# A change to a kernel

A Trainium2 kernel in Tile. Each change is traced through the code before it is run; then its result is given, and at the end why.

## The inputs

From the reference program:

~~~python
D_MODEL = 1024
BATCH = 1
SEQ = 512
DEPTH = 2
N_A_LAYERS = DEPTH // 2
N_B_LAYERS = DEPTH - N_A_LAYERS
LRU_WIDTH = D_MODEL * 3 // 2
LRU_BLOCKS = 16
LRU_BLOCK_W = LRU_WIDTH // LRU_BLOCKS
CONV_WIDTH = 4
LRU_C = 8.0
N_Q_HEADS = 16
N_KV_HEADS = 2
GROUP = N_Q_HEADS // N_KV_HEADS
HEAD_DIM = 64
ATT_WIDTH = N_Q_HEADS * HEAD_DIM
WINDOW = 128
BLOCK = 128
EPS = 1e-6
DEPTH_2 = 1
H_NSA = 4
H_DIL = 6
H_SB = 6
DIL_PAIRS = ((128, 1), (512, 4), (2048, 16))
N_DIL_GROUPS = len(DIL_PAIRS)
H_PER_DIL = H_DIL // N_DIL_GROUPS
CMP_LEN = 32
CMP_STRIDE = 16
CMP_HIDDEN = 128
SEL_BLOCK = 64
SEL_TOPK = 16
WIN_NSA = 512
Q_BLOCK = 128
D_FF = 4 * D_MODEL
N_SOFTMAX_HEADS = H_NSA + H_DIL
RMS_EPS = 1e-6
NEG_INF = -1e30
FORCE_BONUS = 1e4
NSA_Q_W = H_NSA * HEAD_DIM
NSA_KV_W = 6 * HEAD_DIM
NSA_GATE_W = 3 * H_NSA
DIL_W = 3 * H_DIL * HEAD_DIM
SB_W = 3 * H_SB * HEAD_DIM
D_PROJ = NSA_Q_W + NSA_KV_W + NSA_GATE_W + DIL_W + SB_W
D_CAT = (H_NSA + H_PER_DIL + H_SB) * HEAD_DIM
def setup_inputs(seed=0):
    out = dict(first_inputs(seed))
    for name, value in second_inputs(seed + 1).items():
        if name != "x":
            out[name + "_2"] = value
    return out
def setup_inputs(seed=0):
    import zlib
    import numpy as np
    out = dict(_drawn_inputs(seed))
    spreads = {}
    factors = {'a_norm_g': 4.885,
     'a_gate_r_b': 8.0,
     'a_gate_i_b': 8.0,
     'kv_norm_g': 8.0,
     'k_norm_g': 8.0,
     'b_norm_g': 8.0,
     'q_norm_g': 8.0,
     'sinks': 27.627,
     'norm_mix_2': 18.774,
     'norm_mlp_2': 27.88,
     'qk_gain_nsa_2': 40.587,
     'qk_gain_dil_2': 53.004,
     'cmp_pe_2': 24.816}
    for name, (base, spread) in spreads.items():
        noise = np.random.default_rng([zlib.crc32(name.encode()), seed]).standard_normal(out[name].shape)
        drawn = base * np.exp(spread * noise) if base else spread * noise
        out[name] = jnp.asarray(drawn.astype(out[name].dtype))
    for name, factor in factors.items():
        out[name] = (out[name] * factor).astype(out[name].dtype)
    return out
~~~

## The kernel

This version passes the check below. Parts that the changes do not touch are left out, as marked.

~~~python
from contextlib import ExitStack
from itertools import cycle
import numpy as np
import concourse.bass as bass
import concourse.tile as tile
from concourse import mybir
F32 = mybir.dt.float32
F32R = mybir.dt.float32r
I32 = mybir.dt.int32
AF = mybir.ActivationFunctionType
OP = mybir.AluOpType
AX = mybir.AxisListType
P = 128
S = 512
D = 1024
KT = D // P
NB = S // P
EPS = 1e-6
FAR = 1e32
BIG = 3e38
SL_B = [float(np.float32(2.0 ** (-8.0 * (h + 1) / 16))) for h in range(16)]
SL_2 = [float(np.float32(2.0 ** (-8.0 * (i + 1) / 10))) for i in range(10)]
SL_DIL = SL_2[:6]
SL_NSA = SL_2[6:]
LN2_HI = 0.693359375
LN2_LO = -2.12194440e-4
ORDER = mybir.DependencyInfo(mybir.DependencyClass.NoSync, mybir.DependencyReason.DATA)
HI = 0
POOL_FROM = (0, 0)
YS = 4
RL, HB, WD, ZB, SP_ = 3, 14, 8, 8, 12
POOL_S = [(), (), (), (0, 1, 2, 3)]
POOL_D = [(1, 3), (1, 3), (1, 3), (1, 3)]
NI = 0
WB = 6
A8, C4, RW, PB, YB = 4, 5, 5, 6, 3
R = [1.0, 6.0, 0.713, 4.0, 4.0, 6.0, 4.0, 2.0, 2.4, 4.0, 0.65, 4.0]
class Program:
    def __init__(self, ctx, tc, d):
        self.ctx, self.tc, self.nc, self.d = ctx, tc, tc.nc, d
        pool = lambda name, bufs: ctx.enter_context(tc.tile_pool(name=name, bufs=bufs))
        self.const = pool("const", 1)
        self.xp = pool("xres", 1)
        self.xh = pool("xhl", 2)
        self.wr = pool("wraw", 2)
        self.ws = pool("wsplit", WB)
        self.sm = pool("small", 40)
        self.psum = ctx.enter_context(tc.tile_pool(name="psum", bufs=1, space=bass.MemoryType.PSUM))
        self.flip = 0
        self.role = {}
    def phase(self, name, **roles):
        ph = ExitStack()
        self.tp = ph.enter_context(self.tc.tile_pool(name=name, bufs=1))
        self.roles(**roles)
        return ph
    def roles(self, **roles):
        for k, v in roles.items():
            self.role[k] = self.role[v] if v in self.role else cycle(v)
    def ps(self, role):
        tag = "b" + next(self.role[role])
        return self.psum.tile([P, 512], F32, name="ps_" + role, tag=tag, bufs=1)
    def small(self, n, name="c"):
        if name in ("nry", "r64", "rh"):
            return self.sm.tile([P, 8], F32, name=name, tag=name, bufs=2)[:, :n]
        if name in ("cms", "cry", "crt"):
            return self.sm.tile([P, 8], F32, name=name, tag=name, bufs=1)[:, :n]
        if name[:2] in ("ms", "hr", "nr", "nv"):
            return self.sm.tile([P, 32], F32, name=name, tag="sd", bufs=6)[:, :n]
        w = 8 if n <= 8 else 32
        return self.sm.tile([P, w], F32, name=name, tag=f"s{w}", bufs=30 if w == 8 else 4)[:, :n]
    def tmp(self, shape, tag, bufs, dt=F32, name=None):
        return self.tp.tile(shape, dt, name=name or tag, tag=tag, bufs=bufs)
    def nat(self, shape=(P, 512), dt=F32):
        return self.tmp(list(shape), "nat", self.nats, dt)
    def evac(self, out, in_):
        self.flip ^= 1
        if self.flip:
            self.nc.scalar.activation(out, in_, AF.Copy)
        else:
            self.nc.vector.tensor_copy(out, in_)
    def split(self, hi, lo, src, pool=False):
        self.nc.scalar.activation(hi, src, AF.Copy)
        self.low(lo, src, hi, pool)
    def low(self, lo, src, hi, pool):
        eng = self.nc.gpsimd if pool else self.nc.vector
        eng.tensor_tensor(lo, src, hi.bitcast(F32), OP.subtract)
    def rsqrt(self, v, n, name="rs"):
        nc = self.nc
        y = self.small(n, name + "y")
        t = self.small(n, name + "t")
        nc.vector.tensor_scalar(y.bitcast(I32), v.bitcast(I32), -0.5, 1597463007.0, OP.mult, OP.add)
        for _ in range(3):
            nc.vector.scalar_tensor_tensor(t, y, -0.5, y, OP.mult, OP.mult)
            nc.vector.tensor_tensor(t, t, v, OP.mult)
            nc.vector.scalar_tensor_tensor(y, t, 1.5, y, OP.add, OP.mult)
        return y
    def wchunk(self, src, n, kper, per, gains=None):
        nc = self.nc
        raw = self.wr.tile([P, 1024], F32, name="raw", tag="raw")
        nc.sync.dma_start(raw[:, :kper * n], src)
        out = []
        for k0 in range(0, kper, per):
            ks = range(k0, min(k0 + per, kper))
            m = len(ks) * n
            hi = self.ws.tile([P, 512], F32R, name="whi", tag="whi")[:, :m]
            lo = self.ws.tile([P, 512], F32R, name="wlo", tag="wlo")[:, :m]
            src_ = raw[:, k0 * n:k0 * n + m]
            nc.scalar.activation(hi, src_, AF.Copy)
            self.low(lo, src_, hi, self.pool_low)
            out.append((ks, hi.rearrange("p (k n) -> p k n", n=n), lo.rearrange("p (k n) -> p k n", n=n)))
        return out
    def linear(self, src, kt, n, xs, token_major, banks, kper=2):
        nc = self.nc
        nb = NB if token_major else n // P
        for c in range(kt // kper):
            for ks, hi, lo in self.wchunk(src[c], n, kper, 2 if n <= 256 else 1):
                for b in range(nb):
                    if c == 0 and ks[0] == 0:
                        banks.append(self.ps("d"))
                    for j in range(len(ks)):
                        k = c * kper + ks[j]
                        xhi, xlo = xs(k)
                        first, last = k == 0, k == kt - 1
                        m = slice(b * P, (b + 1) * P)
                        if token_major:
                            out = banks[b][:, :n]
                            nc.tensor.matmul(out, lhsT=xhi[:, m], rhs=hi[:, j], start=first, stop=False)
                            nc.tensor.matmul(out, lhsT=xhi[:, m], rhs=lo[:, j], start=False, stop=False)
                            nc.tensor.matmul(out, lhsT=xlo[:, m], rhs=hi[:, j], start=False, stop=last)
                        else:
                            nc.tensor.matmul(banks[b], lhsT=hi[:, j, m], rhs=xhi, start=first, stop=False)
                            nc.tensor.matmul(banks[b], lhsT=hi[:, j, m], rhs=xlo, start=False, stop=False)
                            nc.tensor.matmul(banks[b], lhsT=lo[:, j, m], rhs=xhi, start=False, stop=last)
                    yield
    def linear2(self, src, xs, outs, cls=False):
        nc = self.nc
        banks = []
        for c in range(2):
            for ks, hi, lo in self.wchunk(src[c], 256, 4, 2):
                for b in range(NB):
# ... lines 141 to 144 left out
                    for j in range(2):
                        k = 4 * c + ks[j]
                        xhi, xlo = xs(k)
                        for i, (a_, b_) in enumerate(((xhi, hi), (xhi, lo), (xlo, hi))):
                            mm = nc.tensor.matmul(out, lhsT=a_[:, t], rhs=b_[:, j], start=k == 0 and i == 0 and b % 2 == 0,
                                                  stop=k == KT - 1 and i == 2 and b % 2 == 1)
                            if k == 0 and i == 0:
                                if b % 2 == 0:
                                    opener = mm.ins
                                else:
                                    self.tc.add_manual_dep(mm.ins, opener.name, ORDER, reason="opens the bank")
                    yield
        outs += [banks[b // 2][:, b % 2 * 256:b % 2 * 256 + 256] for b in range(NB)]
    def run(self, *gens):
        for _ in self.mix(*gens):
            pass
    def mix(self, *gens):
        live = [list(g) + [0.0] if isinstance(g, tuple) else [g, 1.0, 0.0] for g in gens]
        while live:
            for item in list(live):
                item[2] += item[1]
                while item[2] >= 1.0 - 1e-9:
                    item[2] -= 1.0
                    try:
                        next(item[0])
                    except StopIteration:
                        live.remove(item)
                        break
            yield
    def setup(self):
        nc, d, const = self.nc, self.d, self.const
        t = lambda name, shape, dt=F32: const.tile(shape, dt, name=name)
        self.x = [self.xp.tile([P, S], F32, name=f"x{k}") for k in range(KT)]
        self.gains = t("gains", [P, 5, KT])
        self.ident = t("ident", [P, P])
        self.apar = t("apar", [P, 8, 12])
        self.ones = t("ones", [P, 1])
        self.fac = t("fac", [P, 32])
        nc.scalar.dma_start(self.gains, d["gains"])
        nc.vector.memset(self.ones, 1.0)
        self.load_x = True
    def warm(self):
        nc = self.nc
        z = self.tmp([P, 512], "tmp", 6)
        nc.vector.memset(z, 0.0)
        ps = self.ps("d")
        for i in range(4):
            nc.tensor.matmul(ps, lhsT=z[:, :P], rhs=z, start=i == 0, stop=i == 3)
    def prep(self, gain):
        self.x2 = [None, None]
        self.ready = {}
        self.x_gain = gain
    def early(self, n):
        for k in range(n):
            self.xs(k)
            yield
    def xs(self, k):
        nc = self.nc
        if k not in self.ready:
            if self.x2[k // 4] is None:
                self.x2[k // 4] = self.xh.tile([P, 4, 2, S], F32R, name="xhl", tag="xhl")
# ... lines 206 to 215 left out
        return self.ready[k]
    def stats(self, bank, sq_tile, rows=True, cls=False):
        nc = self.nc
        acc = []
# ... lines 220 to 250 left out
    def add_residual(self, banks, m0):
        for j, b in enumerate(banks):
            self.nc.vector.tensor_tensor(self.x[m0 + j], b, self.x[m0 + j], OP.add)
    def lam_const(self):
# ... lines 255 to 257 left out
        c = lambda name: self.const.tile([P, n], F32, name=name)
        z, q, r, p, w, u = (c(f"lam{i}") for i in range(6))
        qi = self.const.tile([P, n], I32, name="lamqi")
# ... lines 261 to 293 left out
    def layer_a(self):
        nc, d = self.nc, self.d
        self.pool_low = False
        with self.phase("a", d="012345", t="67"):
# ... lines 298 to 329 left out
            def gate(g):
                gt = []
                yield from self.linear(d["a_w_in"][2 * g + 1], KT, 384, self.xs, False, gt)
                out = []
                for j in range(3):
                    gn = tmp()
                    nc.vector.tensor_tensor(gn, gt[j], self.rb, OP.mult)
                    gg = t("gg", 6)
                    nc.scalar.activation(gg, gn, AF.Tanh, scale=0.5)
                    nc.vector.scalar_tensor_tensor(gg, gg, 1.0, gn, OP.add, OP.mult)
                    out.append(gg)
                st[g].append(out)
            def recur(g):
# ... lines 343 to 369 left out
                if g == 3:
                    y.append(self.xh.tile([P, 4, 2, S], F32R, name="y3", tag="xhl"))
# ... lines 372 to 413 left out
    def urgent(self):
        return self.tc.high_priority(HI)
    def take(self, banks, n):
        out = []
        with self.urgent():
            for t in range(NB):
                r = self.tmp([P, 256], "raw", self.raws) if n <= 256 else self.nat()
                self.evac(r[:, :n], banks[t][:, :n])
                out.append(r)
        return out
    def flip_in(self, src, n, role="t"):
        ps = self.ps(role)
        for i in range(n):
            self.nc.tensor.transpose(ps[:, i * P:(i + 1) * P], src(i), self.ident)
        return ps
    def stack(self, src, heads, dst, ts):
        src = src.rearrange("p (h e) -> p h e", h=heads)
        for h0 in range(0, heads, 4):
            s = self.tmp([P, 4, 2, 64], self.stk, self.stks, F32R, "stk")
            self.split(s[:, :, 0], s[:, :, 1], src[:, h0:h0 + 4], True)
            yield
            ps = self.flip_in(lambda i: s[:, i].rearrange("p c e -> p (c e)").bitcast(F32), 4)
            self.evac(dst[:, h0:h0 + 4, ts], ps.rearrange("p (h t) -> p h t", h=4))
        yield
    def double(self, src, heads, dst, ts):
        nc = self.nc
        s = self.tmp([P, heads, 2, 2, 64], self.stk, self.stks, F32R, "stk")
        v = src.unsqueeze(2).to_broadcast([P, heads, 2, 64])
        self.split(s[:, :, 0], s[:, :, 1], v)
        yield
        ps = self.flip_in(lambda i: s[:, i // 2, i % 2].rearrange("p u e -> p (u e)").bitcast(F32), 2 * heads)
        self.evac(dst[:, :, :, ts], ps[:, :2 * heads * P].rearrange("p (h c t) -> p h c t", h=heads, c=2))
        yield
    def softmax(self, p, sc, tab, slope, neg, den):
        nc = self.nc
        nc.vector.tensor_tensor_reduce(p, sc, tab, slope, BIG, OP.add, OP.min, neg)
        nc.scalar.activation(p, p, AF.Exp, bias=neg, scale=-1.0, accum_out=den)
    def acc(self, group, out, lhsT, rhs, last=False):
        mm = self.nc.tensor.matmul(out, lhsT=lhsT, rhs=rhs, start=not group, stop=last)
        for m in group if last else group[:1]:
            self.tc.add_manual_dep(mm.ins, m.name, ORDER, reason="one group per bank")
        group.append(mm.ins)
    def ptile(self):
        return self.tmp([P, self.pw], "p", self.pbs)
    def turned2(self, blocks):
        n = len(blocks) * P
        ps = self.flip_in(lambda i: blocks[i], len(blocks), "s")
        hi, lo = self.tmp([P, 512], "pt", 4, F32R, "pth"), self.tmp([P, 512], "pt", 4, F32R, "ptl")
        self.split(hi[:, :n], lo[:, :n], ps[:, :n])
        return hi, lo
    def vsplit(self, dst, src, heads, scale):
        v = src.rearrange("p (h e) -> p h e", h=heads)
        self.nc.scalar.activation(dst[:, :, 0:64], v, AF.Copy, scale=scale)
        self.nc.vector.scalar_tensor_tensor(dst[:, :, 64:128], v, scale, dst[:, :, 0:64].bitcast(F32), OP.mult, OP.subtract)
    def fold(self, out, o, n, j):
        if n == 512:
            for c in (0, 256):
                self.fold(out[:, c:c + 256], o[:, c:c + 256], 256, j)
            return
        a_, b_ = slice(64 * j, 64 * j + 64), slice(64 - 64 * j, 128 - 64 * j)
        t = self.tmp([P, 256], "fold", 2)
        tv = t if len(o.shape) == 2 else t.rearrange("p (a q) -> p a q", a=o.shape[1])
        ov = out if len(o.shape) == 2 else out.rearrange("p (a q) -> p a q", a=o.shape[1])
        self.nc.scalar.activation(tv[a_], o[b_], AF.Copy)
        self.nc.vector.tensor_tensor(ov[a_], o[a_], tv[a_], OP.add)
    def pipeline(self, units):
        depth = max(len(u) for u in units)
        for i in range(len(units) + depth - 1):
            for j in range(depth):
                if 0 <= i - j < len(units) and j < len(units[i - j]):
                    units[i - j][j]()
            yield
    @staticmethod
    def idle(n):
        for _ in range(n):
            yield
    @staticmethod
    def seq(*gs):
        for g in gs:
            yield from g
# ... lines 494 to 502 left out
            def consts():
                yield from self.idle(3)
                nc.sync.dma_start(self.rows, d["rows"].partition_broadcast(P))
                nc.sync.dma_start(self.fac, d["fac"])
                nc.sync.dma_start(near, d["near"])
                yield from self.idle(6)
                nc.vector.tensor_scalar(nsink, self.rows[:, 512:528], -1.0, None, OP.mult)
                nc.vector.tensor_tensor(gqk, self.rows[:, 0:64], self.rows[:, 64:128], OP.mult)
                yield from self.idle(5)
                nc.vector.tensor_scalar(self.rb, self.rb, 0.5, None, OP.mult)
# ... lines 513 to 517 left out
            def q_chunk(c, half):
                banks = []
                yield from self.linear2(d["b_w_q"][2 * c + half], self.xs, banks)
                if half == 0:
                    q[c] = big("q").rearrange("p a b s -> p (a b) s")
                raws = self.take(banks, 256)
                banks.clear()
                yield
                self.head_norm(raws, 4, self.fac[:, 8 * c + 4 * half:8 * c + 4 * half + 4])
                yield
                for t in range(NB):
                    yield from self.stack(raws[t], 4, q[c][:, 4 * half:4 * half + 4], slice(t * P, (t + 1) * P))
# ... lines 530 to 532 left out
                def xk(k):
                    t = x2[k // 4]
                    if k not in done:
                        done[k] = t[:, k % 4, 0], t[:, k % 4, 1]
                        g = self.gains[:, 1, k:k + 1]
                        nc.scalar.activation(done[k][0], self.x[k], AF.Copy, scale=g)
                        nc.vector.scalar_tensor_tensor(done[k][1], self.x[k], g, done[k][0].bitcast(F32), OP.mult, OP.subtract)
                    return done[k]
# ... lines 541 to 568 left out
            def attend(c):
                y[c] = big("y")
                units = []
                for hp in range(4):
                    ctx = {}
                    for b in range(NB):
                        units.append(unit(c, hp, b, ctx))
                yield from self.pipeline(units)
# ... lines 577 to 600 left out
                def s1b():
                    p, den = u["p"], u["den"]
                    nc.vector.reciprocal(den, den)
                    if c == 1 and (hp, b) >= POOL_FROM:
                        nc.gpsimd.tensor_tensor(p[:, :, :n], p[:, :, :n], den.unsqueeze(2).to_broadcast([P, 2, n]), OP.mult)
                        return
                    for j in range(2):
                        nc.vector.tensor_scalar(p[:, j, :n], p[:, j, :n], den[:, j:j + 1], None, OP.mult)
                def s2():
                    u["pt"] = self.turned2([u["p"][:, j, i * P:(i + 1) * P] for i in range(nk) for j in range(2)])
# ... lines 611 to 627 left out
                def s4():
                    if b == NB - 1 and (c, hp) in ready:
                        finish()
                    elif b == NB - 1:
                        late[c, hp] = finish
                def finish():
                    g = gate[c, hp]
                    nc.vector.tensor_tensor(g, g, ctx["y"], OP.mult)
                    self.split(y[c][:, hp, 0], y[c][:, hp, 1], g, True)
# ... lines 637 to 655 left out
    def switch(self, order):
        self.roles(d=order)
        return
        yield
    @staticmethod
    def head(gen, n):
        for _ in range(n):
            try:
                next(gen)
            except StopIteration:
                return
            yield
    def mixers(self):
        nc, d = self.nc, self.d
        self.pool_low, self.nats, self.pbs, self.stks, self.raws, self.pw, self.stk = True, 3, PB, 3, RW, 512, "nat"
        with self.phase("c", d="01", s="234", t="5", o="67"):
# ... lines 672 to 704 left out
            def stick_chunk(p):
                banks = []
                yield from self.linear(d["w_sqk"][p], KT, 256, self.xs, False, banks, kper=4)
                dst = tk["s", p] = qkt("sqk") if p else first
                for i in range(2):
                    r = self.nat()
                    nc.vector.tensor_tensor(r, banks[i], self.rb, OP.mult)
                    self.split(dst[:, i, 0], dst[:, i, 1], r, True)
                    yield
# ... lines 714 to 736 left out
            def v_chunk(g, dsts, off=0):
                banks = []
                yield from self.linear2(d["w_g"][g], self.xs, banks, cls=off > 0)
                tiles = dsts()
                for b in range(NB):
                    for i in range(2):
                        self.vsplit(tiles[i][:, b], banks[b][:, i * P:i * P + P], 2, self.rstd[:, off + b:off + b + 1])
                    yield
            def stick_v():
                for i in (1, 2):
                    vst[i] = c4("vst", [P, NB, 2, P])
                return vst[1], vst[2]
            def dil_v():
                for i in ("d1", "d2"):
                    vst[i] = c4("vd", [P, NB, 2, P])
                return vst["d1"], vst["d2"]
            def q_chunk():
                banks = []
                yield from self.linear2(d["w_g"][0], self.xs, banks)
                tk["nq"] = a8("nq", [P, 4, S])
                raws = self.take(banks, 256)
                banks.clear()
                yield
                self.head_norm(raws, 4, self.fac[:, 16:20])
                yield
                for b in range(NB):
                    yield from self.stack(raws[b], 4, tk["nq"], slice(b * P, (b + 1) * P))
# ... lines 764 to 779 left out
            def dil_chunk(g, name, gains, fac, off):
# ... lines 781 to 788 left out
                for b in range(NB):
# ... lines 790 to 795 left out
                    yield
            def scores(out, q, k, rows, qs, ks):
                for i, (a_, b_) in enumerate(((0, 0), (0, 1), (1, 0))):
                    nc.tensor.matmul(out, lhsT=q[rows, a_, qs], rhs=k[rows, b_, ks], start=i == 0, stop=i == 2)
            def stick(p):
                ctx = {}
                return [stick_unit(p, j, bp, ctx) for j in range(2) for bp in range(2)]
# ... lines 803 to 806 left out
                    def f():
                        b = 2 * bp + k
                        n = (b + 1) * P
                        sc = self.ps("s")
                        qk = tk["s", pr]
                        scores(sc[:, :n], qk[:, 0], qk[:, 1], rows, slice(b * P, n), slice(0, n))
                        beta, fail = self.ptile(), self.ptile()
                        nc.scalar.activation(fail[:, :n], sc[:, :n], AF.Sigmoid, scale=-0.125)
                        nc.scalar.activation(beta[:, :n], sc[:, :n], AF.Sigmoid, scale=0.125)
                        nc.gpsimd.tensor_tensor(beta[:, b * P:n], beta[:, b * P:n], tri, OP.mult)
                        nc.vector.tensor_tensor_scan(fail[:, :n][:, ::-1], fail[:, :n][:, ::-1],
                                                     scanm[:, 512 - n:][:, ::-1], 1.0, OP.mult, OP.max)
                        nc.vector.tensor_tensor(beta[:, :n - 1], beta[:, :n - 1], fail[:, 1:n], OP.mult)
                        u["p"].append(beta)
                    return f
                def s2():
                    blk = lambda k, i: u["p"][k][:, i * P:(i + 1) * P]
                    for i0 in range(0, 2 * bp + 2, 2):
                        ii = [i for i in (i0, i0 + 1) if i <= 2 * bp + 1]
                        u["pt"].append(self.turned2([blk(k, i) for i in ii for k in range(2) if k or i <= 2 * bp]))
# ... lines 827 to 844 left out
            def compress():
                for c in range(2):
# ... lines 847 to 856 left out
                    for part in range(4):
# ... lines 858 to 860 left out
                        r1 = raw1.rearrange("p (l n) -> p l n", n=P)
                        self.split(both[:, :, 0], both[:, :, 1], r1, True)
                        for j in range(4):
                            l = part * 4 + j
# ... lines 865 to 881 left out
                    ps = self.ps("k")
                    nc.tensor.matmul(ps[:, 0:64], lhsT=h4.rearrange("p a n -> p (a n)"), rhs=w2[:, c], start=True, stop=True)
                    if c == 1:
                        nc.vector.tensor_copy(vc[:, 0:64], ps[:, 0:64])
# ... lines 886 to 896 left out
                    s = [self.tmp([P, 2, 64], "tiny", 4, F32R, "kn") for _ in range(2)]
                    self.split(s[0], s[1], kn.unsqueeze(1).to_broadcast([P, 2, 64]), True)
                    pt = self.flip_in(lambda i: s[i].rearrange("p u e -> p (u e)").bitcast(F32), 2, "k")
                    self.evac(kc, pt[:, :256].rearrange("p (c t) -> p c t", c=2)[:, :, 0:32])
                    yield
            def cmp_unit(b):
                u = {}
                b4 = lambda v: v.unsqueeze(2).to_broadcast([P, 4, 32])
                def s1():
                    sc = self.ps("s")
                    for h in range(4):
                        for i in range(2):
                            nc.tensor.matmul(sc[:, 32 * h:32 * h + 32], lhsT=tk["nq"][:, h, b * P:(b + 1) * P], rhs=kc[:, i],
                                             start=i == 0, stop=i == 1)
                    s = u["s"] = tiny([P, 4, 32])
                    ng, dn, cf = self.small(4, "cng"), self.small(4, "cdn"), self.small(4, "ccf")
                    nc.vector.tensor_tensor(s, sc[:, :P].rearrange("p (h n) -> p h n", h=4),
                                            ctab[:, b].unsqueeze(1).to_broadcast([P, 4, 32]), OP.add)
                    nc.vector.tensor_tensor(s, s, b4(self.fac[:, 28:32]), OP.mult)
                    nc.vector.tensor_reduce(ng, s, AX.X, OP.min)
                    nc.vector.tensor_scalar(ng, ng, 1e29, None, OP.min)
                    nc.vector.tensor_tensor(s, s, b4(ng), OP.subtract)
                    nc.scalar.activation(s, s, AF.Exp, scale=-1.0)
                    nc.vector.tensor_reduce(dn, s, AX.X, OP.add)
                    nc.vector.tensor_scalar(dn, dn, 1e-30, None, OP.max)
                    nc.vector.reciprocal(cf, dn)
                    nc.vector.tensor_tensor(cf, cf, g12[:, b].rearrange("p (h c) -> p h c", h=4)[:, :, 0], OP.mult)
                    nc.vector.tensor_tensor(s, s, b4(cf), OP.mult)
                def s2():
                    ps = self.flip_in(lambda i: u["s"].rearrange("p h n -> p (h n)"), 1, "s")
                    nc.vector.tensor_tensor(ct[:, b], ps[:, :P].unsqueeze(1).to_broadcast([P, 2, P]),
                                            hsel.unsqueeze(2).to_broadcast([P, 2, P]), OP.mult)
                return [s1, s2]
            def nsa(pr):
                ctx = {}
                return [nsa_unit(pr, b, r, ctx) for b in range(NB) for r in range(2)]
            def nsa_unit(pr, b, r, ctx):
                n = (b + 1) * P
                u = {"p": [], "pt": []}
                def s1():
                    den, neg = self.small(2, "den"), self.small(2, "neg")
                    scs = [self.ps("s") for _ in range(2)]
                    for j in range(2):
                        for i in range(2):
                            nc.tensor.matmul(scs[j][:, :n], lhsT=tk["nq"][:, 2 * pr + j, b * P:n], rhs=tk["nk"][:, r, i, :n],
                                             start=i == 0, stop=i == 1)
                    for j in range(2):
                        p = self.ptile()
                        self.softmax(p[:, :n], scs[j][:, :n], cons[:, 512 - n:512], SL_NSA[2 * pr + j], neg[:, j:j + 1], den[:, j:j + 1])
                        u["p"].append(p)
                    u["den"] = den
                def s2():
                    den = u["den"]
                    nc.vector.reciprocal(den, den)
                    c = 6 * pr + 1 + r
                    nc.vector.tensor_tensor(den, den, g12[:, b, c:c + 4:3], OP.mult)
                    for j in range(2):
                        p = u["p"][j]
                        nc.gpsimd.tensor_tensor(p[:, :n], p[:, :n], den[:, j:j + 1].to_broadcast([P, n]), OP.mult)
                def s3():
                    for i0 in range(0, b + 1, 2):
                        u["pt"].append(self.turned2([u["p"][j][:, i * P:(i + 1) * P] for i in range(i0, min(i0 + 2, b + 1)) for j in range(2)]))
                def s4():
# ... lines 960 to 972 left out
                    if b == 1:
                        ctx["y"] = self.tmp([P, S], "y", YB)
                    ov = o.rearrange("p (b j q) -> p b j q", b=2, j=2)
                    half = ctx["y"][:, (b // 2) * 256:(b // 2) * 256 + 256]
                    for j in range(2):
                        self.fold(half, ov[:, :, j], 256, j)
                    if b == NB - 1:
                        cat[pr] = c4("cat", [P, 2, S], tag="cat")
                        self.split(cat[pr][:, 0], cat[pr][:, 1], ctx["y"], True)
                return [s1, s2, s3, s4]
            def dil_head(h, ctx):
                rows = slice(64 * h, 64 * h + 64)
                p0, p12 = [], []
                st = {}
                def near(bp):
                    def f():
                        if bp == 0:
                            st["n0"], st["d0"] = self.small(4, "n0"), self.small(4, "d0")
                            st["n1"], st["d1"] = self.small(8, "n1"), self.small(8, "d1")
                        sc = self.ps("s")
                        p = self.ptile()
                        for k in range(2):
                            b = 2 * bp + k
                            n = min(b + 1, 2) * P
                            scores(sc[:, 256 * k:256 * k + n], tk["dn"][:, 0], tk["dn"][:, 1], rows, slice(b * P, (b + 1) * P),
                                   slice((b + 1) * P - n, (b + 1) * P))
                        for k in range(2):
                            b = 2 * bp + k
                            n = min(b + 1, 2) * P
                            self.softmax(p[:, 256 * k:256 * k + n], sc[:, 256 * k:256 * k + n], cons[:, 768 - n:768],
                                         SL_DIL[h], st["n0"][:, b:b + 1], st["d0"][:, b:b + 1])
                        p0.append(p)
                    return f
                def far(g):
                    def f():
                        sc = self.ps("s")
                        p = self.ptile()
                        for c in range(4):
                            s = slice(c * P, (c + 1) * P)
                            scores(sc[:, s], tk["dq"][:, g], tk["dk"][:, g], rows, s, s)
                        for c in range(4):
                            s = slice(c * P, (c + 1) * P)
                            at = slice(4 * g + c, 4 * g + c + 1)
                            self.softmax(p[:, s], sc[:, s], cons[:, 768 + P * g:896 + P * g], SL_DIL[2 + 2 * g + h],
                                         st["n1"][:, at], st["d1"][:, at])
                        p12.append(p)
                    return f
                def merge():
                    v = nc.vector
                    g2 = lambda a: a.rearrange("p (g c) -> p g c", g=2)
                    over = lambda a: a.unsqueeze(1).to_broadcast([P, 2, 4])
                    n1, d1, n0, d0 = st["n1"], st["d1"], st["n0"], st["d0"]
                    m1, w1 = self.small(4, "m1"), self.small(8, "w1")
                    v.tensor_tensor(m1, n1[:, 0:4], n1[:, 4:8], OP.min)
                    v.tensor_tensor(g2(w1), g2(n1), over(m1), OP.subtract)
# ... lines 1028 to 1052 left out
                    for c in range(4):
                        nc.tensor.matmul(ps[:, 4 * c:4 * c + 4], lhsT=pick[1][:, c * P:(c + 1) * P], rhs=w0[:, 4:8], start=True, stop=True)
                    fb = self.small(16, "fb").rearrange("p (c b) -> p c b", c=4)
                    fc = self.small(4, "fc")
# ... lines 1057 to 1073 left out
                def diag(b):
                    return p0[b // 2][:, b % 2 * 256 + (P if b else 0):][:, :P]
                def prev(b):
                    return p0[b // 2][:, b % 2 * 256:b % 2 * 256 + P]
                def pv0(half):
                    def f():
                        if half == 0:
                            ctx["o"], ctx["g"] = self.ps("o"), []
                        blocks = []
                        for i in (half, half + 2):
                            blocks += [diag(i)] + ([prev(i + 1)] if i < 3 else [])
                        pt = self.turned2(blocks)
                        for k in range(2):
                            i = half + 2 * k
                            w = 256 if i < 3 else P
                            for e in range(2):
                                self.acc(ctx["g"], ctx["o"][:, i * P:i * P + w], vst["d0"][:, i, h], pt[e][:, 256 * k:256 * k + w],
                                         half + k + e == 3)
                        if half == 0:
                            return
                        if h == 0:
                            ctx["y"] = self.tmp([P, S], "y", YB)
                        self.fold(ctx["y"], ctx["o"], 512, h)
                        ctx["o"], ctx["g"] = self.ps("o"), []
                    return f
                def pv12(g):
                    def f():
                        pt = self.turned2([p12[g][:, c * P:(c + 1) * P] for c in range(4)])
                        for c in range(4):
                            for e in range(2):
                                self.acc(ctx["g"], ctx["o"][:, c * P:(c + 1) * P], vst["d1" if g == 0 else "d2"][:, c, h],
                                         pt[e][:, c * P:(c + 1) * P], g == 1 and c == 3 and e == 1)
                        if g == 1:
                            o = ctx["o"].rearrange("p (c n) -> p n c", c=4)
                            y = ctx["y"].rearrange("p (n c) -> p n c", c=4)
                            t = self.tmp([P, S], "y", YB).rearrange("p (n c) -> p n c", c=4)
                            other = slice(64 - 64 * h, 128 - 64 * h)
                            nc.scalar.activation(t[rows], o[other], AF.Copy)
                            nc.vector.tensor_tensor(y[rows], y[rows], o[rows], OP.add)
                            nc.gpsimd.tensor_tensor(y[rows], y[rows], t[rows], OP.add)
                            if h == 1:
                                tk["y", 3] = ctx["y"]
                    return f
                return [near(0), near(1), far(0), far(1)], [merge, scale], [pv0(0), pv0(1), pv12(0), pv12(1)]
            def dil():
                pk = self.tmp([P, 1032], "wct", 1, name="pick")
                pick[:] = [pk[:, :512], pk[:, 512:1024]]
                for i in range(2):
                    nc.sync.dma_start(pick[i], d["pick"][i])
                ctx = {}
                a_, b_ = dil_head(0, ctx), dil_head(1, ctx)
                for f in a_[0] + a_[1]:
                    f()
                    yield
                for f, g in zip(a_[2], b_[0]):
                    f()
                    g()
                    yield
                for f in b_[1] + b_[2]:
                    f()
                    yield
            pick = []
            nsa_q, nsa_k, raw, cmp = q_chunk(), k_chunk(), raw_chunk(), compress()
            svs, dvs = v_chunk(5, stick_v), v_chunk(6, dil_v, 4)
            ds = [dil_chunk(2, "dn", 2, self.fac[:, 20:24], 0), dil_chunk(3, "dq", 0, self.fac[:, 24:28], 4), dil_chunk(4, "dk", 4, None, 4)]
            ss = [stick_chunk(p) for p in range(3)]
            h = lambda g: self.head(g, 16)
            self.run(self.head(ss[0], 8), self.stats("t", lambda: self.ptile()[:, :S], cls=True), consts())
            self.roles(d="2346")
            self.run(self.head(raw, 32), ss[0])
            next(raw)
            self.roles(d="01", o="6", k="7")
            att = self.pipeline(stick(0))
            self.run(self.seq(h(nsa_q), h(nsa_k)), (att, R[4]), (self.seq(raw, self.mix(cmp, self.seq(self.idle(NI), nsa_q))), R[5]))
            self.run(att)
            self.roles(o="67")
            ct = self.tmp([P, 1032], "wct", 1, name="ct")[:, :1024].rearrange("p (b j q) -> p b j q", b=NB, j=2)
            un = nsa(0)
            att = self.pipeline(un[:2] + [cmp_unit(b) for b in range(NB)] + un[2:] + nsa(1))
            self.run(self.seq(h(ds[0]), h(ds[1]), h(dvs)),
                     (self.seq(raw, self.mix(cmp, self.seq(nsa_q, nsa_k)), self.mix((att, R[6]), self.seq(ds[0], ds[1]))), R[7]))
            self.run(att)
            self.run(h(ds[2]), dvs)
            att = self.seq(ds[2], dil())
            self.run(self.seq(self.head(ss[1], 8), h(svs), self.head(ss[2], 8)), (self.mix((att, R[8]), self.seq(self.idle(6), ss[1], svs)), R[9]))
            self.run(att)
            late = self.xh.tile([P, 4, 2, S], F32R, name="late", tag="xhl")
            self.split(late[:, 0, 0], late[:, 0, 1], tk["y", 0], True)
            parts = lambda k: cat[k] if k < 2 else late[:, k - 2]
            ys = lambda k: (parts(k)[:, 0], parts(k)[:, 1])
            att = self.seq(ss[2], self.pipeline(stick(1) + stick(2)))
            self.run(self.seq(*(self.out_part(d["w_out_2"][j][0:1], ys, j) for j in range(4))), (att, R[10]))
            self.run(att)
            for i, k in enumerate((3, 1, 2)):
                self.split(late[:, i + 1, 0], late[:, i + 1, 1], tk["y", k], True)
            self.roles(d="01234567")
            for j in range(4):
                if j == 2:
                    self.prep(self.gains[:, 4])
                self.run(self.out_part(d["w_out_2"][j][1:2], lambda k: ys(3 + k), j), (self.early(4) if j > 1 else self.idle(0), 1.0))
    def out_part(self, src, xs, j):
        banks = []
        yield from self.linear(src, 3, 256, xs, False, banks, kper=3)
        self.add_residual(banks, 2 * j)
        yield
    def mlp(self):
        nc, d = self.nc, self.d
        self.pool_low = False
        half = lambda n: slice(256 * n, 256 * n + 256)
        with self.phase("m", d="0123", t="7", e="4567"):
            t = lambda name, bufs: self.tmp([P, S], name, bufs)
            sums = [[t(f"v{n}{i}", 1) for i in range(2)] for n in range(7)]
            r2 = self.tmp([P, NB], "r2", 1)
            hs = {}
            v = nc.vector.tensor_tensor
            def up(g):
                banks = []
                yield from self.linear(d["w_up"][g], KT, 512, self.xs, False, banks)
                for j in range(4):
                    r = t("relu", RL)
                    hs[g, j] = t("hs", HB)
                    nc.scalar.activation(r, banks[j], AF.Relu)
                    nc.vector.scalar_tensor_tensor(hs[g, j], banks[j], 0.0, r, OP.max, OP.mult)
            def turned(n, h):
                ps = self.ps("d")
                for j in range(4):
                    nc.tensor.transpose(ps[:, j * P:(j + 1) * P], self.x[4 * h + j][:, n * P:(n + 1) * P], self.ident)
                return ps
            def down(c):
# ... lines 1203 to 1220 left out
                for n, (s, m, fs, fm) in enumerate(steps):
                    bank = [self.ps("e") for _ in range(2)]
                    ops = []
                    for p in range(4):
# ... lines 1225 to 1228 left out
                        sh, sl = (self.tmp([P, 256], "sp", SP_, F32R, n_) for n_ in ("sph", "spl"))
                        self.split(sh, sl, s[p], p in POOL_S[c])
                        wh, wl = (self.ws.tile([P, 512], F32R, name=n_, tag=n_) for n_ in ("whi", "wlo"))
                        self.split(wh, wl, m[p], p in POOL_D[c])
                        ops.append(((sh, wh), (sh, wl), (sl, wh)))
                        if c < 3 or n < 6:
# ... lines 1235 to 1244 left out
            def product(bank, ops, p, i):
                for k, (x_, y_) in enumerate(ops[0]):
                    nc.tensor.matmul(bank, lhsT=x_[:, i * P:(i + 1) * P], rhs=y_, start=p == 0 and k == 0, stop=p == 3 and k == 2)
            def collect(c, n, i, bank, s):
# ... lines 1249 to 1255 left out
                def finish(acc, part, tok, col, more=None):
                    r = r2[:, 2 * tok + i:2 * tok + i + 1]
                    v(acc, acc, part, OP.add)
                    nc.vector.scalar_tensor_tensor(acc, acc, r, turned(2 * tok + i, col), OP.mult, OP.add)
                    if more is not None:
                        nc.vector.scalar_tensor_tensor(acc, more, r, acc, OP.mult, OP.add)
                    nc.sync.dma_start(d["out"][2 * tok + i][:, col], acc)
# ... lines 1263 to 1274 left out
                elif n == 6:
                    finish(x4, q, 1, 0, bank)
            stats = self.stats("t", lambda: t("relu", RL), False)
            self.run(up(0), stats)
            nc.vector.tensor_tensor(r2, self.rstd[:, :NB], self.rstd[:, :NB], OP.mult)
            self.roles(d="4567")
            self.run(up(1))
            self.roles(d="0123")
            for c in range(4):
                dn = down(c)
                if c < 3:
                    self.run(up(2 * c + 2))
                self.run(self.head(dn, 20))
                if c < 3:
                    self.run(up(2 * c + 3))
                self.run(dn)
def program(tc, d):
    with ExitStack() as ctx:
        p = Program(ctx, tc, d)
        p.setup()
        p.layer_a()
        p.layer_b()
        p.mixers()
        p.mlp()
def wide(w, groups, kper=2):
    kt = w.shape[0] // P
    out = []
    for cols in groups:
        g = w[:, cols].reshape(kt // kper, kper, P, len(cols)).transpose(0, 2, 1, 3)
        out.append(g.reshape(kt // kper, P, kper * len(cols)))
    return np.ascontiguousarray(np.stack(out))
def arrange(i):
# ... lines 1307 to 1312 left out
    d["apar"] = np.ascontiguousarray(np.stack(
        [cols(v) for v in (*i["a_conv_w"][0], i["a_conv_b"][0], i["a_gate_r_b"][0], i["a_gate_i_b"][0], i["a_lambda"][0])], 1))
    d["rows"] = np.concatenate([i["k_norm_g"], i["q_norm_g"][0], *i["qk_gain_nsa_2"][0], *i["qk_gain_dil_2"][0], i["sinks"][0]])
    groups = []
    for g in range(4):
        groups += [r(384 * g, 384 * g + 384), r(1536 + 384 * g, 1920 + 384 * g)]
    d["a_w_in"] = wide(i["a_w_in"][0], groups)
    bd = np.zeros((2, 4, P, 7, P), np.float32)
    pairs = [(0, 0), (1, 0), (0, 1), (1, 1), (2, 1), (1, 2), (2, 2)]
    for t, name in enumerate(("a_gate_r_w", "a_gate_i_w")):
        for g in range(4):
            full = np.zeros((384, 384), np.float32)
            for j in range(4):
                full[96 * j:96 * j + 96, 96 * j:96 * j + 96] = i[name][0, 4 * g + j]
            for n, (k, m) in enumerate(pairs):
                bd[t, g, :, n] = full[P * k:P * k + P, P * m:P * m + P]
    d["a_bd"] = bd.reshape(2, 4, P, 7 * P)
    halves = [r(0, 512), r(512, 1024)]
    d["a_w_out"] = wide(i["a_w_out"][0], halves)
    d["w_kv"] = wide(i["w_kv"], [r(0, 256)], 4)[0]
    w = wide(i["b_w_in"][0], [r(256 * j, 256 * j + 256) for j in range(8)], 4)
    d["b_w_q"], d["b_w_g"] = w[:4], w[4:]
    d["b_w_out"] = wide(i["b_w_out"][0], [r(256 * j, 256 * j + 256) for j in range(4)], 4)
    w = i["w_in_2"][0]
    kv, gt, dl, st = 256, 640, 652, 1804
    h = lambda j: r(kv + 64 * j, kv + 64 * j + 64)
    dil = lambda j: r(dl + P * j, dl + P * j + P)
    stk = lambda j: r(st + P * j, st + P * j + P)
    d["w_sqk"] = wide(w, [stk(j) + stk(3 + j) for j in range(3)], 4)
    d["w_g1"] = wide(w, [h(0) + h(1) + stk(6) + dil(6) + r(gt, gt + 12)])[0]
    d["w_g"] = wide(w, [r(0, 256), h(2) + h(4) + h(3) + h(5), dil(0) + dil(3), dil(1) + dil(2), dil(4) + dil(5),
                        stk(7) + stk(8), dil(7) + dil(8)], 4)
    rows = r(0, 256) + r(384, 512) + r(256, 384) + r(512, 768)
    d["w_out_2"] = wide(i["w_out_2"][0][rows], [r(256 * j, 256 * j + 256) for j in range(4)], 3)
    d["cmp_pe"] = np.ascontiguousarray(i["cmp_pe_2"][0].reshape(2, 16, P).transpose(2, 0, 1))
    d["cmp_w1"] = np.ascontiguousarray(
        i["cmp_w1_2"][0].reshape(2, 4, 4, P, P).transpose(0, 1, 3, 2, 4).reshape(2, 4, P, 512))
    d["cmp_w2"] = np.ascontiguousarray(i["cmp_w2_2"][0].transpose(1, 0, 2))
    d["w_up"] = wide(i["w_up_2"][0], [r(512 * j, 512 * j + 512) for j in range(8)])
    wd = i["w_down_2"][0].reshape(4, 2, 2, 2, P, 2, 512)
    d["w_down"] = np.ascontiguousarray(wd.transpose(0, 5, 2, 1, 4, 3, 6)).reshape(4, 4, 2, P, 2, 512)
    d.update(constants())
    return d
def constants():
    f = np.float32
    q = np.arange(P)[:, None]
    c = {"ident": np.eye(P, dtype=f)}
    dist = q + P - np.arange(256)[None]
    near = lambda ok: np.where(ok, dist, FAR).astype(f)
    c["near"] = near((dist >= 0) & (dist < P))
    full = q + 384 - np.arange(512)[None]
    cls = 4 * (q - np.arange(P)[None])
# ... lines 1365 to 1378 left out
def build(d):
    import concourse.bacc as bacc
    nc = bacc.Bacc("TRN2", target_bir_lowering=False, num_devices=1)
    aps = {n: nc.dram_tensor(n, a.shape, mybir.dt.from_np(a.dtype), kind="ExternalInput").ap() for n, a in d.items()}
    aps["out"] = nc.dram_tensor("out", (NB, P, 2, 512), F32, kind="ExternalOutput").ap()
    with tile.TileContext(nc, schedule_with_timeline_sim=True) as tc:
        program(tc, aps)
    return nc
def kernel(**inputs):
    from concourse.bass_utils import run_bass_kernel_spmd
    d = arrange({k: np.asarray(v) for k, v in inputs.items()})
    nc = build(d)
    res = run_bass_kernel_spmd(nc, [d], core_ids=[0])
    out = res.results[0]["out"]
    return np.ascontiguousarray(out.reshape(1, S, D))
~~~

## The check

Each version is built for the chip and then run in the instruction-level simulator with its race detector on. The run must end, and the outputs must be finite and agree with the reference within bounds. A version can fail by a data race, a semaphore race, a deadlock, NaN or inf, wrong values, a read of memory that it has not written, or a refusal by the build. The simulator fills memory that was never written with NaN and refuses most reads of bytes that still belong to an earlier tile. Tile gives a tile its slot at its first write; tiles of one tag take their slots in the order in which the code first writes them, while other ready work may be reordered; a deadlock over slots is found when the kernel is built.

## Change 1, to the kernel above

~~~diff
--- before.py
+++ after.py
@@ -33,8 +33,8 @@
 POOL_D = [(1, 3), (1, 3), (1, 3), (1, 3)]
 NI = 0
 WB = 6
-A8, C4, RW, PB, YB = 4, 5, 5, 6, 3
-R = [1.0, 6.0, 0.713, 4.0, 4.0, 6.0, 4.0, 2.0, 2.4, 4.0, 0.65, 4.0]
+A8, C4, RW, PB, YB = 4, 5, 5, 6, 5
+R = [1.0, 6.0, 0.713, 4.0, 4.0, 6.0, 4.0, 2.0, 2.4, 4.0, 2.0, 1.0]
 class Program:
     def __init__(self, ctx, tc, d):
         self.ctx, self.tc, self.nc, self.d = ctx, tc, tc.nc, d
@@ -1144,36 +1144,38 @@
             next(raw)
             self.roles(d="01", o="6", k="7")
             att = self.pipeline(stick(0))
-            self.run(self.seq(h(nsa_q), h(nsa_k)), (att, R[4]), (self.seq(raw, self.mix(cmp, self.seq(self.idle(NI), nsa_q))), R[5]))
+            self.run(self.seq(h(nsa_q), h(nsa_k), self.head(ss[1], 8)),
+                     (att, R[4]), (self.seq(raw, self.mix(cmp, self.seq(nsa_q, nsa_k))), R[5]))
             self.run(att)
             self.roles(o="67")
             ct = self.tmp([P, 1032], "wct", 1, name="ct")[:, :1024].rearrange("p (b j q) -> p b j q", b=NB, j=2)
             un = nsa(0)
             att = self.pipeline(un[:2] + [cmp_unit(b) for b in range(NB)] + un[2:] + nsa(1))
-            self.run(self.seq(h(ds[0]), h(ds[1]), h(dvs)),
-                     (self.seq(raw, self.mix(cmp, self.seq(nsa_q, nsa_k)), self.mix((att, R[6]), self.seq(ds[0], ds[1]))), R[7]))
+            self.run(self.seq(h(svs), h(ds[0]), h(ds[1])),
+                     (self.seq(raw, self.mix(cmp, self.seq(nsa_q, nsa_k)), self.mix((att, R[6]), self.seq(ss[1], svs, ds[0]))), R[7]))
             self.run(att)
-            self.run(h(ds[2]), dvs)
-            att = self.seq(ds[2], dil())
-            self.run(self.seq(self.head(ss[1], 8), h(svs), self.head(ss[2], 8)), (self.mix((att, R[8]), self.seq(self.idle(6), ss[1], svs)), R[9]))
+            att = self.pipeline(stick(1))
+            self.run(self.seq(h(ds[2]), h(dvs), self.head(ss[2], 8)), (self.mix((att, R[8]), self.seq(svs, ds[0], ds[1], ds[2], dvs, ss[2])), R[9]))
             self.run(att)
             late = self.xh.tile([P, 4, 2, S], F32R, name="late", tag="xhl")
-            self.split(late[:, 0, 0], late[:, 0, 1], tk["y", 0], True)
             parts = lambda k: cat[k] if k < 2 else late[:, k - 2]
             ys = lambda k: (parts(k)[:, 0], parts(k)[:, 1])
-            att = self.seq(ss[2], self.pipeline(stick(1) + stick(2)))
-            self.run(self.seq(*(self.out_part(d["w_out_2"][j][0:1], ys, j) for j in range(4))), (att, R[10]))
+            put = lambda i, k: self.split(late[:, i, 0], late[:, i, 1], tk["y", k], True)
+            att = self.mix(self.seq(ds[2], dvs, dil()), (self.seq(ss[2], self.pipeline(stick(2))), R[11]))
+            put(0, 0)
+            put(1, 1)
+            self.run(self.seq(*(self.out_part(d["w_out_2"][j][0:2], 4, ys, j) for j in range(4))), (att, R[10]))
             self.run(att)
-            for i, k in enumerate((3, 1, 2)):
-                self.split(late[:, i + 1, 0], late[:, i + 1, 1], tk["y", k], True)
+            put(2, 2)
+            put(3, 3)
             self.roles(d="01234567")
             for j in range(4):
                 if j == 2:
                     self.prep(self.gains[:, 4])
-                self.run(self.out_part(d["w_out_2"][j][1:2], lambda k: ys(3 + k), j), (self.early(4) if j > 1 else self.idle(0), 1.0))
-    def out_part(self, src, xs, j):
+                self.run(self.out_part(d["w_out_2"][j][2:3], 2, lambda k: ys(4 + k), j), (self.early(4) if j > 1 else self.idle(0), 1.0))
+    def out_part(self, src, kt, xs, j):
         banks = []
-        yield from self.linear(src, 3, 256, xs, False, banks, kper=3)
+        yield from self.linear(src, kt, 256, xs, False, banks)
         self.add_residual(banks, 2 * j)
         yield
     def mlp(self):
@@ -1342,8 +1344,8 @@
     d["w_g1"] = wide(w, [h(0) + h(1) + stk(6) + dil(6) + r(gt, gt + 12)])[0]
     d["w_g"] = wide(w, [r(0, 256), h(2) + h(4) + h(3) + h(5), dil(0) + dil(3), dil(1) + dil(2), dil(4) + dil(5),
                         stk(7) + stk(8), dil(7) + dil(8)], 4)
-    rows = r(0, 256) + r(384, 512) + r(256, 384) + r(512, 768)
-    d["w_out_2"] = wide(i["w_out_2"][0][rows], [r(256 * j, 256 * j + 256) for j in range(4)], 3)
+    rows = r(0, 256) + r(384, 768) + r(256, 384)
+    d["w_out_2"] = wide(i["w_out_2"][0][rows], [r(256 * j, 256 * j + 256) for j in range(4)])
     d["cmp_pe"] = np.ascontiguousarray(i["cmp_pe_2"][0].reshape(2, 16, P).transpose(2, 0, 1))
     d["cmp_w1"] = np.ascontiguousarray(
         i["cmp_w1_2"][0].reshape(2, 4, 4, P, P).transpose(0, 1, 3, 2, 4).reshape(2, 4, P, 512))
~~~

### Trace

**Step 1. Hunks in order.**
- `YB` goes 3 to 5 (tag "y", [P,512] F32, 2 KiB a slot). `R[10]` goes 0.65 to 2.0, and `R[11]` goes 4.0 to 1.0.
- First run: adds `self.head(ss[1], 8)`, and `nsa_k` joins `nsa_q` in the third stream.
- Second run: heads `svs`, `ds[0]`, `ds[1]`; the tails are `ss[1], svs, ds[0]`.
- Third run: `stick(1)` beside the heads of `ds[2]`, `dvs`, `ss[2]` and the tails.
- Fourth run: `dil()` mixed with `stick(2)` at `R[11]`, beside `out_part` on two weight chunks; `put` fills `late`.
- `out_part` gains `kt` and drops `kper=3`. Host `w_out_2` is reordered and uses `kper=2`.

**Step 2. Weight layout.** Does the new row order match the operands? `D_CAT` is 12*64 = 768, so `wide` gives kt = 6 and an array of (3, P, 512) per j. `src[c]` is [P, 512], and `raw[:, :kper * n]` is 2*256 = 512 columns. Shapes agree. Operands k = 0,1 are `cat`, rows 0-256. k = 2 is `late[:,0]`, stick 0, and rows 384-512 come third. k = 3 is `put(1, 1)`, rows 512-640. k = 4 is `put(2, 2)`, rows 640-768. k = 5 is `put(3, 3)`, `tk["y", 3]`, rows 256-384. The second pass uses `[2:3]`, kt = 2 and `ys(4 + k)`. Values pair correctly.

**Step 3. Shared generators.** Can two streams break a generator by both calling `next`? They alternate and never nest, and `head` returns on `StopIteration`. `linear` with kt = 8, kper = 4, n = 256 yields 2*2*2 = 8 times, so `head(ss[1], 8)` issues all its matmuls. `linear2` yields 2*2*4 = 16, matching `h`. `run` ends only when every stream is exhausted. So run 3 finishes `ds[2]`, `dvs`, `ss[2]` and `stick(1)`, and in run 4 the names `ds[2], dvs` and `ss[2]` yield nothing.

**Step 4. Banks of role d.** `ss[1]` leaves b0 and b1 unread until run 2, whose first step writes `svs` to b0. The new tile waits on the evacuation `nc.vector.tensor_tensor(r, banks[i], self.rb, OP.mult)`, which does not need `svs`. No cycle appears on the printed lines. The bank allocation in `linear2` and the body of `dil_chunk` are left out.

**Step 5. `late` against `xhl`.** `late` needs one of two slots held by the x splits. The heads in run 3 trace every `xs` reader before `put(0, 0)`, and `tk["y", 1]` comes from `stick(1)`, finished in run 3. That closes it.

**Step 6. Tag "y" and tag "pt".** With five y slots, run 4 holds the `stick(2)` y, the dil y and its temporaries; y0 and y1 are released after `put`. For "pt" (4 slots), a `stick` unit with bp = 1 makes two `turned2` calls, four tiles. With four units and four stages the pipeline lasts 7 ticks, and dil reaches `pv0(0)` at its 7th step (near, near, far, far, merge, scale, pv0). Only the last unit's final stage follows, with its pt tiles already placed. No cycle there.

**Step 7. Tag "p", run 4.** `ptile` has `self.pbs` = `PB` = 6 slots. Who holds them when dil and `stick(2)` run one step each? Dil's `near(0)`, `near(1)`, `far(0)`, `far(1)` take one each (N0, N1, G0, G1). None is freed before merge, since merge reads `n1[:, 0:4], n1[:, 4:8]`, which need both far steps; the p tiles are consumed later still in `pv0` and `pv12`. Formerly dil ran to its end before `stick(1) + stick(2)` began, so this sharing is new.

A stick step writes `fail` (F), then `beta` (B). F is last read by `nc.vector.tensor_tensor(beta[:, :n - 1], beta[:, :n - 1], fail[:, 1:n], OP.mult)`, which also needs B. B lives until `s2`, which reads `u["p"][k]` for both k. The inner `f` takes k from outside and ends `return f`, which is the form of one stage per k. The unit's returned list is left out, so that reading rests on this form.

**Step 8. Run by hand, stages [k=0, k=1, s2, ...].** Order in the code:
- Round 1: N0; F,B of u0 k0. Live after F goes: N0, B00 (2).
- Round 2: N1; F,B of u1 k0; F,B of u0 k1. Live: N0, N1, B00, B10, B01 (5). The peak was 6 and fits.
- Round 3: G0 (6). F of u2 k0 needs a slot; `s2` of u0 can run early and frees B00 and B01, leaving N0, N1, B10, G0 (4). F,B of u2 k0 reach 6, then F goes: N0, N1, G0, B10, B20 (5). Then u1 k1: F11 is the sixth, and B11 needs a seventh.

**Step 9. Can anything free a slot there?** F11 waits for the multiply with B11. B10 waits for `s2` of u1, which reads B11. B20 waits for `s2` of u2, whose k = 1 tile comes after B11 in tag order. N0, N1 and G0 wait for merge, which needs G1, written in round 4, also after B11. First writes of one tag keep the code's order, so G1 cannot overtake. Every holder waits on B11, and B11 waits for a holder: a cycle.

**Step 10. Is the alignment sure?** The inner mix advances dil by 1.0 and stick by `R[11]` = 1.0, dil first, and the exhausted generators cost no ticks. The outer `R[10]` scales both alike. If both k sat in one stage the six slots would suffice: at G1 the holders would be N0, N1, G0 and u2's two betas. The finding therefore depends on the split stages.

**Step 11. Remaining places.** `out_part` uses whi/wlo with m = 2*256 = 512, which fits [P,512]. The growth of "y" is 4 KiB a partition; the total cannot be formed from the printed lines. The `a8` and `c4` definitions are left out.

**Step 12. Weighing.** Weights, residual pieces and bank hand-overs close. The cycle over tag "p" in run 4 is a slot deadlock, met while the kernel is built, so no value is ever computed. The forecast is a deadlock, with the doubt lying in the unseen stage list of the stick unit.

Verdict before the run: it deadlocks (chance of passing: 25 in 100).

### Result

The version deadlocked.

~~~text
DeadlockException: Deadlock detected!
Tile ps_s_8093 (needed by I-8094, InstMatmult from kernel.py::799) is waiting for a slot of tag 'b2' of pool 'psum' (bufs=1); all of that tag's slots are held by ps_s_8052.
Tile p_8056 (needed by I-8059, InstActivation from kernel.py::815) is waiting for a slot of tag 'p' (without tag= or offset=, a tile's tag is its name) of pool 'c' (bufs=6); all of that tag's slots are held by p_7956, p_7979, p_7994, p_8020, p_8045, p_8057.
Tile ps_s_8115 (needed by I-8116, InstMatmult from kernel.py::427) is waiting for a slot of tag 'b4' of pool 'psum' (bufs=1); all of that tag's slots are held by ps_s_8071.
Tile whi_8832 (needed by I-8834, InstActivation from kernel.py::108) is waiting for a slot of tag 'whi' (without tag= or offset=, a tile's tag is its name) of pool 'wsplit' (bufs=6); all of that tag's slots are held by whi_8656, whi_8678, whi_8700, whi_8731, whi_8772, whi_8776.
Tile raw_8927 (needed by I-8928, InstDMACopy from kernel.py::100) is waiting for a slot of tag 'raw' (without tag= or offset=, a tile's tag is its name) of pool 'wraw' (bufs=2); all of that tag's slots are held by raw_8830, raw_8888.
If the tiles on a line above must be live at the same time, raise bufs= for their tag or give some of them another tag.
  line 1392, in kernel: nc = build(d)
  line 1386, in build: with tile.TileContext(nc, schedule_with_timeline_sim=True) as tc:
~~~

## Trying a fix

Step 9 found this cycle over tag "p". The `fail` tile p_8057 holds the sixth slot of `bufs=6`, and the `beta` tile p_8056, written at line 815, waits. A repair must keep `stick(2)` off "p" until dil's peak has passed; idle ticks need no extra memory.

~~~diff
--- before.py
+++ after.py
@@ -1162,5 +1162,5 @@
             ys = lambda k: (parts(k)[:, 0], parts(k)[:, 1])
             put = lambda i, k: self.split(late[:, i, 0], late[:, i, 1], tk["y", k], True)
-            att = self.mix(self.seq(ds[2], dvs, dil()), (self.seq(ss[2], self.pipeline(stick(2))), R[11]))
+            att = self.mix(self.seq(ds[2], dvs, dil()), (self.seq(ss[2], self.idle(13), self.pipeline(stick(2))), R[11]))
             put(0, 0)
             put(1, 1)
~~~

At tick 14 dil's second `pv0(1)` leaves two p tiles, and the first stick stage raises the count to 4. Tick 15 peaks at 5, and tick 16 at 6 after dil's last read, so six slots suffice in code order. Tags "pt" and "y" and the o banks likewise meet little overlap. No tile is added. The remaining doubt is the unseen SBUF total with `YB` at 5, the left-out stages, or a fault behind the deadlock; passing is likely. Chance of passing: 80 in 100.

The patched version passed the check.

The run confirms that 13 idle ticks end the deadlock; the patched version was not run on a chip. The patch cures the fault for the check and keeps six "p" slots. It gives up most of the overlap: `stick(2)` now meets only the last three of dil's 16 ticks. The forecast's counts rest on the left-out stage list. Nothing tested `YB` at 5 alone, so the need for it is not proven. The word "must" before the patch is too strong: the message names more slots for the tag or another tag for some tiles as other ways.

## Why change 1 failed

The rule that decides the case comes from the check's description: first writes of one tag keep code order. A generator that holds tiles until a consumer behind later first writes of that tag can therefore lock the slots. Before the change, `dil()` ran to its end before the generator with `stick(1) + stick(2)` began, so their needs never added up.

On a chip. The build stops while the instructions are being ordered, so no program exists and nothing reaches a chip.

The trace in hindsight. Steps 7 to 9 decided it, and their holders match the message one for one. Step 10 is false where it says: "If both k sat in one stage the six slots would suffice". In the same round, right after `far(1)`, the four dil tiles, the last unit's first beta and its second `fail` would fill six, and its second beta would be a seventh. The dil tiles end at `pv0` and `pv12`, whose "pt" tiles follow that unit's `s2` in code order, so that form would stick too (not run). Hence "The finding therefore depends on the split stages" is also false. The ids settle the open doubt: 7994, 8045 and 8056 fit one stage per k, which steps 6 to 8 had read from a left-out list. The failed build left "pt" in step 6 open. The patched version passed with the change's other lines in place, so this does not stop it there; for run 4 this holds only with the later start of `stick(2)`.

To carry over. When a change interleaves two generators that once ran one after the other, count the slots of each shared tag round by round, including tiles held until a consumer that sits behind later first writes of that tag.
